# Two transformer blocks with hybrid attention, gated mixing and modulated feed-forward layers

A Trainium2 kernel in Tile, and a series of changes to it. Each change is traced through the code, then its result is given.

`block1` runs `attention1` and a ReLU feed-forward, and `block2` runs gated feed-forwards around `mix`; activations are held in SBUF as `[P, KT, T]` tiles, while `mix` also keeps its gates and a spill tile in DRAM. The float32 operands of the large products are split into a high and a low F32R part, and `mm3` or `mm3k` forms such a product as three matmuls per k tile. `wtile` streams weights by DMA through three slots each of `raw`, `wh` and `wl`, with the Scalar and Vector engines making the split. PSUM banks are handed out per role by cycling over a string of bank digits, and scratch tiles rotate by tag in `wk`, `sm` and `a2`. The scheduler derives all semaphores from tile accesses, so the code order of writers and readers and the release of slots decide correctness.

## The inputs

The reference program's inputs, by name, type and shape:

~~~text
x: float32 [1, 512, 1024]
meta_tokens: float32 [16, 1024]
norm_mix_w: float32 [1, 1024]
w_in: float32 [1, 1024, 2320]
w_gate_up: float32 [1, 16, 256]
b_gate: float32 [1, 256]
gla_norm_w: float32 [1, 128]
sinks: float32 [1, 8]
w_out: float32 [1, 1024, 1024]
norm_ff_w: float32 [1, 1024]
w_ff1: float32 [1, 1024, 4096]
w_ff2: float32 [1, 4096, 1024]
final_norm_w: float32 [1024]
c_2: float32 [1, 1024]
w_ada_2: float32 [1, 1024, 9216]
b_ada_2: float32 [1, 9216]
g_ff1_2: float32 [1, 1024]
w1_gate_2: float32 [1, 1024, 2816]
w1_up_2: float32 [1, 1024, 2816]
w1_down_2: float32 [1, 2816, 1024]
g_mix_2: float32 [1, 1024]
w_in_2: float32 [1, 1024, 7168]
lambda_q1_2: float32 [1, 64]
lambda_k1_2: float32 [1, 64]
lambda_q2_2: float32 [1, 64]
lambda_k2_2: float32 [1, 64]
g_subln_2: float32 [1, 128]
conv_w_2: float32 [1, 4, 1024]
conv_b_2: float32 [1, 1024]
w_mq_2: float32 [1, 4, 256, 256]
w_mk_2: float32 [1, 4, 256, 256]
w_mv_2: float32 [1, 4, 256, 256]
w_if_2: float32 [1, 3, 4, 256, 8]
b_if_2: float32 [1, 8]
ml_skip_2: float32 [1, 1024]
g_mlnorm_2: float32 [1, 1024]
w_proj_a_2: float32 [1, 1024, 1024]
w_proj_b_2: float32 [1, 1024, 1024]
w_out_2: float32 [1, 1024, 1024]
g_ff2_2: float32 [1, 1024]
w2_gate_2: float32 [1, 1024, 2816]
w2_up_2: float32 [1, 1024, 2816]
w2_down_2: float32 [1, 2816, 1024]
g_final_2: float32 [1024]
~~~

## The kernel

This version passes the check below. Parts that the changes do not touch are left out, as marked.

~~~python
import itertools
import numpy as np
from contextlib import ExitStack
import concourse.bass as bass
import concourse.tile as tile
from concourse import mybir
F32 = mybir.dt.float32
F32R = mybir.dt.float32r
I32 = mybir.dt.int32
U8 = mybir.dt.uint8
BF16 = mybir.dt.bfloat16
AF = mybir.ActivationFunctionType
ALU = mybir.AluOpType
AX = mybir.AxisListType
PSUM = bass.MemoryType.PSUM
P = 128
T = 512
D = 1024
KT = D // P
NB = T // P
NMETA = 16
NEG = -1.0e30
# ... lines 23 to 25 left out
FFN_CH = (8, 7, 7)
NPRE = 2
PS_A = dict(mm="01", ga="23", sw="4", pt="56", po="7")
MM5, AT2, PG1 = "01234", "56", "7"
PS_M = dict(mm="01", sc="456", pn="27", pt="3")
PS_D = dict(mm="01", pt="3", po="2")
MM6, AT6 = "014567", "23"
LG = 2
NQD = 2
PLAN = "q0 q1 p0 q3 p1 q2 g0 s0 s2 p2 g1 s1 p3 r3 g2 r2 g3 s3 r0 r1 o0 o1 o2 o3 t01 t23"
LOG1P = None
def log1p_coefs():
    n = 200
    x = (np.cos(np.pi * (np.arange(n) + 0.5) / n) + 1) / 2
    c = np.polynomial.chebyshev.Chebyshev.fit(x, np.log1p(x) / x, 8, domain=[0, 1])
    p = c.convert(kind=np.polynomial.Polynomial)
    return [float(v) for v in p.coef]
class Kern:
    def __init__(self, tc, I, O, ctx):
# ... lines 45 to 47 left out
        self.cst = ep(tc.tile_pool(name="cst", bufs=1))
        self.wp = ep(tc.tile_pool(name="wp", bufs=3))
        self.sm = ep(tc.tile_pool(name="sm", bufs=2))
        self.wk = ep(tc.tile_pool(name="wk", bufs=2))
        self.dr = ep(tc.tile_pool(name="dr", bufs=1, space=bass.MemoryType.DRAM))
        self.roles = None
        self.outer = ep(tc.tile_pool(name="pso", bufs=1, space=PSUM))
        ctx.callback(lambda: self.pse.close())
        self.load_consts()
    def dump(self, name, ap):
        if name in self.O:
            if ap.dtype != F32:
                ap = ap.bitcast(F32)
            self.nc.sync.dma_start(out=self.O[name], in_=ap)
    def load_consts(self):
        nc, c, I = self.nc, self.cst, self.I
        ld = nc.sync.dma_start
        def const(name, shape=None, dt=F32):
            ap = I[name]
            t = c.tile(list(shape or ap.shape), dt, name="c_" + name)
            ld(out=t, in_=ap)
            return t
        self.vecs = const("vecs")
        self.ones = c.tile([P, P], F32, name="ones")
        nc.vector.memset(self.ones, 1.0)
        nc.scalar.activation(out=self.sm.tile([P, 1], F32, name="warm", tag="warm", bufs=1), in_=self.ones[:, 0:1], func=AF.Copy)
    def vec(self, name, n=KT):
        o = VOFF[name]
        return self.vecs[:, o:o + n]
    def wtile(self, name, i, nk=KT, pieces=1, dst=None):
        nc, wp = self.nc, self.wp
        raw = wp.tile([P, KT, P], F32, name="raw", tag="raw", bufs=3)
        wh, wl = dst or (wp.tile([P, KT, P], F32R, name=t, tag=t, bufs=3) for t in ("wh", "wl"))
        flat = lambda t, s: t.rearrange("p k m -> p (k m)")[:, s]
        n = nk * P // pieces
        for j in range(pieces):
            s = slice(j * n, (j + 1) * n)
            nc.sync.dma_start(out=flat(raw, s), in_=self.I[name][i][:, s])
            self.split(flat(wh, s), flat(wl, s), flat(raw, s))
        return wh, wl
    def split(self, h, l, src):
        nc = self.nc
        nc.scalar.activation(out=h, in_=src, func=AF.Copy)
        nc.vector.tensor_tensor(out=l, in0=src, in1=h.bitcast(F32), op=ALU.subtract)
    def mm3(self, ps, wh, wl, xh, xl, nk=KT, order=None):
        mm = self.nc.tensor.matmul
        order = order or range(nk)
        for k in order:
            mm(ps, lhsT=wl[:, k], rhs=xh[:, k], start=(k == order[0]), stop=False)
            mm(ps, lhsT=wh[:, k], rhs=xl[:, k], start=False, stop=False)
            mm(ps, lhsT=wh[:, k], rhs=xh[:, k], start=False, stop=(k == order[-1]))
    def mm3k(self, ps, ah, al, bh, bl, k, last=KT - 1):
        mm = self.nc.tensor.matmul
        mm(ps, lhsT=al, rhs=bh, start=(k == 0), stop=False)
        mm(ps, lhsT=ah, rhs=bl, start=False, stop=False)
        mm(ps, lhsT=ah, rhs=bh, start=False, stop=(k == last))
    def tok_major(self, name, i0, xh, xl, extra=None):
        ps = [self.mmps() for _ in range(NB)]
        for k2 in range(4):
            wh, wl = self.wtile(name, i0 + k2)
            wh, wl = (w.rearrange("p (a b) m -> p a (b m)", a=2) for w in (wh, wl))
            for j in range(NB):
                s = slice(j * P, (j + 1) * P)
                for kk in range(2):
                    k = 2 * k2 + kk
                    self.mm3k(ps[j], xh[:, k, s], xl[:, k, s], wh[:, kk], wl[:, kk], k)
            if extra:
                for kk in range(2):
                    k = 2 * k2 + kk
                    self.mm3k(extra[2][:NMETA], extra[0][:, k], extra[1][:, k], wh[:, kk], wl[:, kk], k)
        return ps
    def psum(self, pairs=False, **banks):
        if not self.roles or self.pairs != pairs:
            if self.roles:
                self.pse.close()
            self.pse = ExitStack()
            self.inner = self.pse.enter_context(self.tc.tile_pool(name="psi", bufs=1, space=PSUM))
        self.pairs = pairs
        self.roles = {k: itertools.cycle(v) for k, v in banks.items()}
        self.bufs = {k: len(v) for k, v in banks.items()}
    def bank(self, role):
        b = next(self.roles[role])
        return (self.outer if b in "0123" else self.inner).tile([P, T], F32, name=role, tag="b" + b)
    def bank2(self, role):
        return self.inner.tile([P, 2, T], F32, name=role, tag="p" + next(self.roles[role]))
    def mmps(self):
        return self.bank("mm")
    def atps(self):
        return self.bank("at")
    def gemm(self, name, i, xh, xl, nk=KT, order=None, w=None):
        wh, wl = w or self.wtile(name, i, nk)
        ps = self.mmps()
        self.mm3(ps, wh, wl, xh, xl, nk, order)
        return ps
    def rsqrt(self, out, x, scale, eps):
        nc = self.nc
        p, n = x.shape
        v = self.sm.tile([P, n], F32, name="rs_v", tag=f"rs_v{n}")[:p]
        t = self.sm.tile([P, n], F32, name="rs_t", tag=f"rs_t{n}")[:p]
# ... lines 147 to 153 left out
    def ssq_add(self, st, src, k, scale=None):
        nc = self.nc
        n = src.shape[-1]
        kw = {} if scale is None else {"scale": scale}
        if k == 0:
            st["acc"] = self.wk.tile([P, T], F32, name="ssq", tag=st.get("tag", "ssq"), bufs=1)[:, :n]
            return nc.scalar.activation(out=st["acc"], in_=src, func=AF.Square, **kw)
        sq = self.wk.tile([P, T], F32, name="sq", tag="sq")[:, :n]
        nc.scalar.activation(out=sq, in_=src, func=AF.Square, **kw)
        if True:
            nc.vector.tensor_tensor(out=st["acc"], in0=st["acc"], in1=sq, op=ALU.add)
    def col_sums(self, st):
        ps = self.atps()
        nb = st["acc"].shape[-1] // P
        for i, a in enumerate((st["acc"],)):
            for j in range(nb):
                self.nc.tensor.matmul(ps[:, j:j + 1], lhsT=a[:, j * P:(j + 1) * P], rhs=self.ones[:, 0:1],
                                      start=(i == 0 and j == 0), stop=(j == nb - 1), skip_group_check=True)
        return ps[:, :nb]
    def bcast(self, rcol):
        nc = self.nc
        nb = rcol.shape[-1]
        dg = self.wk.tile([P, NB, P], F32, name="dg", tag="dg", bufs=1)[:, :nb]
        nc.vector.tensor_tensor(out=dg, in0=self.ident.unsqueeze(1).to_broadcast([P, nb, P]),
                                in1=rcol.unsqueeze(2).to_broadcast([P, nb, P]), op=ALU.mult)
        ps = self.atps()[:, :nb * P]
        nc.tensor.matmul(ps, lhsT=self.ones, rhs=dg.rearrange("p a b -> p (a b)"), start=True, stop=True)
        return ps
    def block1(self):
        nc, tc = self.nc, self.tc
        ld = nc.scalar.dma_start
        I = self.I
        mm = nc.tensor.matmul
        act = nc.scalar.activation
        V = nc.vector
        self.uh = self.cst.tile([P, KT, T], F32R, name="uh")
        self.ul = self.cst.tile([P, KT, T], F32R, name="ul")
        uh, ul = self.uh, self.ul
        with tc.tile_pool(name="a1", bufs=1) as ap:
            self.attention1(ap)
        self.rpe = ExitStack()
        self.res = self.rpe.enter_context(tc.tile_pool(name="rp", bufs=1)).tile([P, KT, T], F32, name="res")
# ... lines 196 to 202 left out
        for m in range(KT):
# ... lines 204 to 210 left out
            if m == 7:
                self.ada_start(self.ue.enter_context(tc.tile_pool(name="ada", bufs=1)))
        self.dump("h1", res)
        rc = self.sm.tile([P, NB], F32, name="rc", tag="rc")
        self.rsqrt(rc, self.col_sums(acc), 1.0 / D, EPS1)
        rp = self.bcast(rc)
        R = self.wk.tile([P, T], F32, name="R", tag="R", bufs=1)
        act(out=R, in_=rp, func=AF.Copy)
        with tc.tile_pool(name="hid", bufs=1) as hp:
            t0 = 0
            for ci, ch in enumerate(FF1_CH):
                hh = []
                for t in range(ch):
                    ps = self.gemm("w_ff1", t0 + t, vh, vl)
                    r = self.wk.tile([P, T], F32, name="r1", tag="e1")
                    V.scalar_tensor_tensor(out=r, in0=ps, scalar=0.0, in1=R, op0=ALU.max, op1=ALU.mult)
                    h = hp.tile([P, T], F32R, name="hh", tag="hh", bufs=11)
                    l = hp.tile([P, T], F32R, name="hl", tag="hl", bufs=11)
# ... lines 229 to 245 left out
    def ada_start(self, pool):
        nc = self.nc
        self.adp = pool
        self.mods = self.cst.tile([P, 72], F32, name="mods")
        self.sh, self.G = [None] * 3, [None] * 3
        self.ada_i = 0
        self.cb = pool.tile([P, D], F32, name="cb", bufs=1)
        nc.scalar.dma_start(out=self.cb, in_=self.I["c_row"].to_broadcast([P, D]))
        th = pool.tile([P, D], F32, name="cth", tag="adaw", bufs=2)
# ... lines 255 to 257 left out
    def ada_step(self, n=1):
        nc = self.nc
        for _ in range(n):
            i = self.ada_i
            if i >= 72:
                return
            w = self.adp.tile([P, D], F32, name="adaw", tag="adaw", bufs=2)
            nc.scalar.dma_start(out=w, in_=self.I["w_ada"][i])
            j = self.adp.tile([P, D], BF16, name="adaj", tag="adaj", bufs=1)
            ins = nc.vector.tensor_tensor_reduce(out=j, in0=w, in1=self.cb, scale=0.5, scalar=self.vec("b_ada_2", 72)[:, i:i + 1],
                                                 op0=ALU.mult, op1=ALU.add, accum_out=self.mods[:, i:i + 1])
            self.tc.keep_in_program_order(ins)
            self.ada_i += 1
    def ada_gain(self, i):
        V, c = self.nc.vector, self.cst
        mod = lambda j: self.mods[:, 8 * j:8 * j + 8]
        assert self.ada_i >= 24 * i + 16
        self.sh[i] = mod(3 * i)
        g = self.G[i] = c.tile([P, KT], F32, name=f"G{i}")
        V.scalar_tensor_tensor(out=g, in0=mod(3 * i + 1), scalar=1.0, in1=self.vec(("g_ff1_2", "g_mix_2", "g_ff2_2")[i]), op0=ALU.add, op1=ALU.mult)
        if i == 0:
            V.tensor_tensor(out=g, in0=g, in1=self.vec("final_norm_w"), op=ALU.mult)
    def ada_gate(self, i):
        mod = lambda j: self.mods[:, 8 * j:8 * j + 8]
        assert self.ada_i >= 24 * i + 24
        if i == 1:
            return mod(5)
        g = self.cst.tile([P, KT], F32, name=f"gt{i}")
        self.nc.vector.tensor_scalar(out=g, in0=mod(3 * i + 2), scalar1=0.5, scalar2=None, op0=ALU.mult)
        return g
    def second_set(self):
        up = self.ue.enter_context(self.tc.tile_pool(name="up", bufs=1))
        return tuple(up.tile([P, KT, T], F32R, name=n) for n in ("vh", "vl"))
    def boundary_tile(self, m):
        if m == 0:
            self.acc1, self.acc2 = {}, {"tag": "R2"}
        self.presplit(0, m, (self.uh, self.ul))
        self.ssq_add(self.acc1, self.res[:, m], m)
        self.ssq_add(self.acc2, self.res[:, m], m, scale=self.vec("final_norm_w")[:, m:m + 1])
        if m < 2 * NPRE:
            self.prebias("wgu1", m, 0)
    def boundary_scales(self):
        V = self.nc.vector
        sm = self.sm
        r1 = sm.tile([P, NB], F32, name="rc", tag="rc")
        self.rsqrt(r1, self.col_sums(self.acc1), 1.0 / D, EPS1)
        s2 = sm.tile([P, NB], F32, name="s2", tag="s2")
        V.tensor_tensor(out=s2, in0=self.col_sums(self.acc2), in1=r1, op=ALU.mult)
        V.tensor_tensor(out=s2, in0=s2, in1=r1, op=ALU.mult)
        r2 = sm.tile([P, NB], F32, name="r2", tag="r2")
# ... lines 308 to 310 left out
    def norm_scale(self, st):
        ps = self.col_sums(st)
        rc = self.sm.tile([P, NB], F32, name="rc", tag="rc")[:, :ps.shape[-1]]
        self.rsqrt(rc, ps, 1.0 / D, EPS2)
        return rc
    def presplit(self, i, k, dst):
        nc, g = self.nc, self.G[i][:, k:k + 1]
        nc.scalar.activation(out=dst[0][:, k], in_=self.res[:, k], func=AF.Copy, scale=g)
        nc.vector.scalar_tensor_tensor(out=dst[1][:, k], in0=self.res[:, k], scalar=g, in1=dst[0][:, k].bitcast(F32), op0=ALU.mult, op1=ALU.subtract)
    def prebias(self, name, j, i):
        nc, V = self.nc, self.nc.vector
        if j == 0:
            self.pb = self.sm.tile([P, 8], F32, name="pb", tag="pb")
        raw = self.wp.tile([P, KT, P], F32, name="raw", tag="raw", bufs=3)
        nc.sync.dma_start(out=raw.rearrange("p k m -> p (k m)"), in_=self.I[name][j])
        a = self.wk.tile([P, P], F32, name="pa", tag="pa")
# ... lines 327 to 332 left out
    def bcast_copy(self, rcol):
        Rp = self.bcast(rcol)
        R = self.wk.tile([P, T], F32, name="R", tag="R", bufs=1)
        self.nc.scalar.activation(out=R, in_=Rp, func=AF.Copy)
        return Rp, R
    def modulate(self, i, R, dst):
        V, act = self.nc.vector, self.nc.scalar.activation
        for k in range(KT):
            t = self.wk.tile([P, T], F32, name="ut", tag="e1")
            sh = self.sh[i][:, k:k + 1]
            V.scalar_tensor_tensor(out=t, in0=self.res[:, k], scalar=self.G[i][:, k:k + 1], in1=R, op0=ALU.mult, op1=ALU.mult)
            act(out=dst[0][:, k], in_=t, func=AF.Identity, bias=sh)
            V.scalar_tensor_tensor(out=dst[1][:, k], in0=t, scalar=sh, in1=dst[0][:, k].bitcast(F32), op0=ALU.add, op1=ALU.subtract)
    def ffn(self, n, i, scale, pre, u, each, ada=None, final=False):
        nc, V, act, mm = self.nc, self.nc.vector, self.nc.scalar.activation, self.nc.tensor.matmul
        res, wgu, wd = self.res, f"wgu{n}", f"wd{n}"
        with self.tc.tile_pool(name=f"hid_{n}", bufs=1) as hp:
            gt = None
            t0 = 0
            for ci, ch in enumerate(FFN_CH):
                hh = []
                def hidden(r):
                    h = hp.tile([P, T], F32R, name="hh", tag="hh", bufs=10)
                    l = hp.tile([P, T], F32R, name="hl", tag="hl", bufs=10)
                    self.split(h, l, r)
                    hh.append((h, l))
                for t in range(ch):
                    if ci == 0 and t < NPRE:
# ... lines 361 to 368 left out
                        r = self.wk.tile([P, T], F32, name="sg", tag="e1")
                        r2 = self.wk.tile([P, T], F32, name="su", tag="e2")
                        V.tensor_tensor(out=r, in0=pg, in1=R, op=ALU.mult)
                        act(out=r, in_=r, func=AF.Silu, bias=bg)
                        V.tensor_tensor(out=r2, in0=pu, in1=R, op=ALU.mult)
                        V.scalar_tensor_tensor(out=r, in0=r2, scalar=bu, in1=r, op0=ALU.add, op1=ALU.mult)
                        hidden(r)
                        if t == NPRE - 1 and len(rcol) > 1:
                            rp = self.bcast(rcol[1])
                            later = list(range(KT))
                        continue
                    pg = self.gemm(wgu, 2 * (t0 + t), *u)
                    pu = self.gemm(wgu, 2 * (t0 + t) + 1, *u)
                    r = self.wk.tile([P, T], F32, name="sg", tag="e1")
                    act(out=r, in_=pg, func=AF.Silu)
                    V.tensor_tensor(out=r, in0=pu, in1=r, op=ALU.mult)
                    hidden(r)
                    if ci == 0 and len(rcol) > 1:
                        for k in later[:2]:
                            self.tc.keep_in_program_order(V.scalar_tensor_tensor(
                                out=res[:, k], in0=res[:, k], scalar=self.vec("final_norm_w")[:, k:k + 1], in1=rp, op0=ALU.mult, op1=ALU.mult))
                        del later[:2]
                    if ada and ci == 1 and t < 6:
                        self.gate_weights(t)
                    if ada:
                        self.ada_step(1)
                if gt is None:
                    gt = self.ada_gate(i)
                if final and ci == len(FFN_CH) - 1:
                    ws = []
                    for c in range(2):
                        cs = slice(c * T // 2, (c + 1) * T // 2)
                        for m in range(KT):
                            if c == 0:
                                store = (t.rearrange("p k n -> p (k n)")[:, m % 4 * D:m % 4 * D + ch * P].rearrange("p (k n) -> p k n", k=ch)
                                         for t in (pre if m < 4 else u))
                                ws.append(self.wtile(f"{wd}_{ci}", m, ch, dst=tuple(store)))
                            wh, wl = ws[m]
                            ps = self.mmps()[:, :T // 2]
                            for k, (h, l) in enumerate(hh):
                                self.mm3k(ps, wh[:, k], wl[:, k], h[:, cs], l[:, cs], k, ch - 1)
                            V.scalar_tensor_tensor(out=res[:, m, cs], in0=ps, scalar=gt[:, m:m + 1], in1=res[:, m, cs], op0=ALU.mult, op1=ALU.add)
# ... lines 411 to 423 left out
    def block2(self):
        nc, tc, I = self.nc, self.tc, self.I
        V, act = nc.vector, nc.scalar.activation
        A, B = (self.uh, self.ul), (self.vh, self.vl)
        st = {}
        self.dump("x2", self.res)
        def each(m):
            if m == 0:
                self.ada_step(72)
                self.ada_gain(1)
            self.presplit(1, m, B)
            self.ssq_add(st, self.res[:, m], m)
            if m < 4:
                self.prebias("w_g", m, 1)
# ... lines 438 to 441 left out
        self.res = self.rpe.enter_context(tc.tile_pool(name="rp2", bufs=1)).tile([P, KT, T], F32, name="res2")
# ... lines 443 to 446 left out
        B = self.second_set()
# ... lines 448 to 460 left out
        def each3(m, c, cs):
            self.ssq_add(st3[c], res[:, m, cs], m)
            act(out=res[:, m, cs], in_=res[:, m, cs], func=AF.Copy, scale=gf[:, m:m + 1])
            if m < KT - 1:
                return
            Rp = self.bcast(self.norm_scale(st3[c]))
            for k in range(0, KT, 2):
                o = res[:, k:k + 2, cs]
                V.tensor_tensor(out=o, in0=o, in1=Rp.unsqueeze(1).to_broadcast([P, 2, T // 2]), op=ALU.mult)
                (nc.scalar if k % 4 else nc.sync).dma_start(out=self.O["out"][:, k:k + 2, cs], in_=o)
# ... lines 471 to 473 left out
    def mix(self, scale, pre):
        nc, tc, I = self.nc, self.tc, self.I
        V, act, mm, tr = nc.vector, nc.scalar.activation, nc.tensor.matmul, nc.tensor.transpose
        self.gates = [self.dr.tile([P, T], F32, name=f"gate{m}") for m in range(16)]
        self.spill = self.dr.tile([P, KT, T], F32, name="spill")
# ... lines 479 to 483 left out
        pb2 = self.sm.tile([P, 8], F32, name="pb2", tag="pb")
        V.tensor_scalar(out=pb2[:, :4], in0=pb[:, :4], scalar1=0.5, scalar2=None, op0=ALU.mult)
        for j in range(4):
            t = self.wk.tile([P, T], F32, name="tg_o", tag="e1")
# ... lines 488 to 494 left out
        with tc.tile_pool(name="g4", bufs=1) as g4:
            n = [0]
            def unit(dt=F32):
                n[0] += 1
                return g4.tile([P, 1032], dt, name=f"g4_{n[0]}", tag="g4", bufs=22)
            self.unit = unit
            cw = self.sm.tile([P, 40], F32, name="cw", tag="cw", bufs=1)
# ... lines 502 to 506 left out
            rjp = rj.enter_context(tc.tile_pool(name="rj", bufs=1))
            cgs = [rjp.tile([P, 16, 36], F32R, name=n) for n in ("cgh", "cgl")]
            with tc.tile_pool(name="m1", bufs=1) as m1:
                cg = self.cg.rearrange("p h (k c) -> p (h k) c", c=8)
                for j in (0, 8):
                    cgf = self.wk.tile([P, T], F32, name="cgf", tag="e1")[:, :288].rearrange("p (a b) -> p a b", a=8)
# ... lines 513 to 527 left out
            with tc.tile_pool(name="m1g", bufs=1) as m1:
# ... lines 529 to 534 left out
            with tc.tile_pool(name="m2", bufs=1) as m2:
                mkT = m2.tile([P, P], F32, name="maskT")
                nc.scalar.dma_start(out=mkT, in_=I["maskT"])
                gm = self.sm.tile([P, 16], F32, name="gm", tag="gm", bufs=1)
# ... lines 539 to 543 left out
            with tc.tile_pool(name="d", bufs=1) as dp:
# ... lines 545 to 559 left out
            with tc.tile_pool(name="mg", bufs=1) as mg:
                for m in range(KT):
                    r = []
                    for j, nm, y in ((1, "w_pb", self.yb), (0, "w_pa", self.ya)):
                        tg = mg.tile([P, T], F32, name="tg", tag="tg", bufs=6)
# ... lines 565 to 569 left out
                        t = self.wk.tile([P, T], F32, name="mt", tag=f"e{j + 1}")
# ... lines 571 to 577 left out
    def gate_tile(self, n, w=None):
        nc = self.nc
        for _ in range(n):
# ... lines 581 to 585 left out
            t = self.wk.tile([P, T], F32, name="tg_o", tag="R", bufs=1)
            nc.scalar.activation(out=t, in_=ps, func=AF.Tanh, scale=0.5)
            nc.scalar.dma_start(out=self.gates[m], in_=t)
    def ml_conv(self, h, m1, cw):
# ... lines 590 to 594 left out
        xs += [m1.tile([P, 2, T], F32R, name=n, tag=n, bufs=2) for n in ("xch", "xcl")]
        for i in range(2):
            m = 2 * h + i
            ps = self.gemm("w_xm", m, self.uh, self.ul)
            act(out=xm[:, i, 3:], in_=ps, func=AF.Copy)
            y = self.wk.tile([P, T], F32, name="cy", tag="e1")
            V.tensor_scalar(out=y, in0=xm[:, i, 3:], scalar1=cw[:, 24 + m:25 + m], scalar2=cw[:, 32 + m:33 + m], op0=ALU.mult, op1=ALU.add)
            for j in range(3):
                V.scalar_tensor_tensor(out=y, in0=xm[:, i, j:j + T], scalar=cw[:, 8 * j + m:8 * j + m + 1], in1=y, op0=ALU.mult, op1=ALU.add)
            th = self.wk.tile([P, T], F32, name="cth", tag="e2")
# ... lines 605 to 610 left out
    def gate_weights(self, step):
        nc, tr = self.nc, self.nc.tensor.transpose
        pair, part = divmod(step, 3)
        if step == 0:
            self.cg = self.cst.tile([P, 4, 32], F32, name="cg")
            wif = self.cst.tile([P, 24, 8], F32, name="wif")
            nc.sync.dma_start(out=wif, in_=self.I["w_if"])
            self.wif = [self.cst.tile([P, 24, 8], F32R, name=n) for n in ("wifh", "wifl")]
            self.split(*self.wif, wif)
        fh, fl = self.wif
        ps = self.mmps()
        h = 2 * pair + max(part - 1, 0)
        wh, wl = (t.rearrange("p (a b) m -> p a (b m)", b=2) for t in (self.wtile("wT_mqk", h) if part else self.wtile("wT_mv", pair)))
        for e in range(4):
            if part:
                n, j, i, last = 0, 8 * (e // 2) + 2 * h + e % 2, e, 3
            else:
                n, j, i, last = e // 2, 16 + 2 * (h + e // 2) + e % 2, e % 2, 1
            self.mm3k(ps[:8, 256 * n:256 * n + 256], fh[:, j], fl[:, j], wh[:, e], wl[:, e], i, last)
        n = 256 if part else T
        t = self.wk.tile([P, T], F32, name="cgT", tag="e1")[:8, :n]
        nc.scalar.activation(out=t, in_=ps[:8, :n], func=AF.Copy)
        pt = self.atps()
        for i in range(n // P):
            tr(pt[:, 8 * i:8 * i + 8], t[:, i * P:(i + 1) * P], self.ident[:8, :8])
        if part:
            nc.vector.tensor_copy(out=self.cg[:, h, :16], in_=pt[:, :16])
        else:
            nc.vector.tensor_copy(out=self.cg[:, h:h + 2, 16:], in_=pt[:, :32].rearrange("p (a b) -> p a b", a=2))
    def ml_qkv(self, h, xs):
        nc, V, act = self.nc, self.nc.vector, self.nc.scalar.activation
        wqk = self.wtile("w_mqk", h)
        if h % 2 == 0:
            self.wv = self.wtile("w_mv", h // 2)
        half = lambda t: t.rearrange("p (a b) -> p a b", a=2)[:, :, :T]
        q, k = half(self.unit()), half(self.unit())
        v = self.unit()[:, :4 * 257].rearrange("p (a b) -> p a b", a=4)
        nc.gpsimd.memset(v[:, :, 256:257], 1.0)
        for which, dst in enumerate((q, k)):
            for m in range(2):
                ps = self.mmps()
                for kt in range(2):
                    j = 4 * which + 2 * m + kt
                    self.mm3k(ps, wqk[0][:, j], wqk[1][:, j], xs[2][:, kt], xs[3][:, kt], kt, 1)
                if m == 0:
                    act(out=dst[:, m], in_=ps, func=AF.Copy)
                else:
                    V.tensor_copy(out=dst[:, m], in_=ps)
        wv = [w.rearrange("p (a b) m -> p a (b m)", b=2)[:, 2 * (h % 2):2 * (h % 2) + 2] for w in self.wv]
        for j2 in range(2):
            ps = self.mmps()
            for j in (2 * j2, 2 * j2 + 1):
                for kt in range(2):
                    s = slice(j * P, (j + 1) * P)
                    self.mm3k(ps[:, (j % 2) * 256:(j % 2 + 1) * 256], xs[0][:, kt, s], xs[1][:, kt, s], wv[0][:, kt], wv[1][:, kt], kt, 1)
            act(out=v[:, 2 * j2:2 * j2 + 2, :256], in_=ps.rearrange("p (a b) -> p a b", a=2), func=AF.Copy)
        self.q.append(q)
        self.k.append(k)
        self.v.append(v)
    def ml_gate_in(self, h, xs, cgs, pg):
        for kt in range(4):
            x = xs[2:4] if kt < 2 else xs[0:2]
            n = 4 * h + kt
            self.mm3k(pg[:36], cgs[0][:, n], cgs[1][:, n], x[0][:, kt % 2], x[1][:, kt % 2], n, 15)
    def ml_gates(self, m1, pg):
# ... lines 676 to 678 left out
        g = lambda nm: m1.tile([4, T], F32, name=nm)
# ... lines 680 to 686 left out
        X = m1.tile([36, T], F32, name="gX")
        nc.gpsimd.memset(X, 0.0)
        cm = sm.tile([4, 8], F32, name="cm", tag="cm", bufs=1)
# ... lines 690 to 701 left out
        def rest():
# ... lines 703 to 706 left out
            cols = sm.tile([P, NB, 4], F32, name="cols", tag="cols", bufs=1)
            V.tensor_copy(out=cols, in_=ptv[:, :, 0:4])
            em = sm.tile([P, NB, 4], F32, name="em", tag="em_", bufs=1)
            act(out=em, in_=ptv[:, :, 32:36], func=AF.Exp, scale=-1.0)
            RJ = m1.tile([4, 10, P], F32, name="RJ")
# ... lines 712 to 715 left out
            for j in range(NB):
# ... lines 717 to 720 left out
                for i in range(j + 1, NB):
                    V.tensor_scalar(out=RJ[:, o], in0=Mr[:, bl(i)], scalar1=d, scalar2=None, op0=ALU.add)
                    o += 1
                    if i < NB - 1:
                        nd = sm.tile([4, 1], F32, name="nd", tag="nd", bufs=6)
                        V.tensor_tensor(out=nd, in0=d, in1=bend(i), op=ALU.add)
                        d = nd
            self.rows = self.dr.tile([4, 10 * P], F32, name="rows")
# ... lines 729 to 731 left out
    def ml_head(self, h, m2, mkT, gm, cols, em):
# ... lines 733 to 735 left out
        W = m2.tile([P, 10, P], F32, name="W", tag="W", bufs=2)
        nc.sync.dma_start(out=W.rearrange("p a b -> p (a b)"), in_=self.rows[h:h + 1].to_broadcast([P, 10 * P]))
        sc = []
        for j in range(NB):
# ... lines 740 to 746 left out
            s = m2.tile([P, n], F32, name="sc", tag=f"sc{j}", bufs=1)
            V.scalar_tensor_tensor(out=s, in0=pk[:, :n], scalar=1.0 / 16, in1=w, op0=ALU.mult, op1=ALU.mult)
            sc.append(s)
        nt = m2.tile([P, NB, 257], F32, name="nt", tag="nt", bufs=1)
        for i in range(NB):
# ... lines 752 to 754 left out
            if i % 2:
                V.tensor_copy(out=nt[:, i], in_=pn[:, :257])
            else:
                act(out=nt[:, i], in_=pn[:, :257], func=AF.Copy)
        den = nt[:, :, 256]
        r = sm.tile([P, NB], F32, name="mr", tag="mr")
        V.scalar_tensor_tensor(out=r, in0=den, scalar=-1.0, in1=den, op0=ALU.mult, op1=ALU.max)
        V.tensor_tensor(out=r, in0=r, in1=em[:, :, h], op=ALU.max)
        V.reciprocal(out=r, in_=r)
        ss = sm.tile([P, NB], F32, name="ss", tag="ss")
        jk = self.wk.tile([P, T], F32, name="sq", tag="sq")
        for i in range(NB):
            act(out=jk[:, :256], in_=nt[:, i, :256], func=AF.Square, scale=r[:, i:i + 1], accum_out=ss[:, i:i + 1])
        rs = sm.tile([P, NB], F32, name="rs", tag="rs")
# ... lines 769 to 772 left out
        pos = [self.gemm("w_op", 2 * h + f, self.uh, self.ul) for f in range(2)]
        for f in range(2):
            m = 2 * h + f
            po = pos[f]
            th = self.wk.tile([P, T], F32, name="oth", tag="e2")
            act(out=th, in_=po, func=AF.Tanh, scale=0.5)
            sx = self.wk.tile([P, T], F32, name="sx", tag="e1")
            act(out=sx, in_=self.xc[h][:, f], func=AF.Copy, scale=gm[:, 8 + m:9 + m])
            pt = self.bank("pt")
            for i in range(NB):
                tr(pt[:, i * P:(i + 1) * P], nt[:, i, f * P:(f + 1) * P], self.ident)
# ... lines 784 to 789 left out
            if "yb" in self.O:
                nc.sync.dma_start(out=self.O["yb"][:, m], in_=sx)
    def va_half(self, i):
        act, V = self.nc.scalar.activation, self.nc.vector
# ... lines 794 to 804 left out
    def diff_lambda(self, dp):
        nc, V, act = self.nc, self.nc.vector, self.nc.scalar.activation
        lv = dp.tile([P, 4, 64], F32, name="lv")
        nc.scalar.dma_start(out=lv, in_=self.I["lam_row"].to_broadcast([P, 4, 64]))
        s = self.sm.tile([P, 4], F32, name="lam", tag="lam", bufs=1)
        jk = dp.tile([P, 64], F32, name="lj")
# ... lines 811 to 817 left out
    def diff_qk(self, h, c2, s2, gate=False):
# ... lines 819 to 821 left out
        for i, nm in enumerate(("w_qa", "w_ka")):
            ps = self.gemm(nm, h, self.uh, self.ul)
            t = self.wk.tile([P, T], F32, name="rt", tag="e1")
            ts = self.wk.tile([P, T], F32, name="rs_", tag="e2")
# ... lines 826 to 836 left out
    def diff_head(self, h, dp, qk, va, nlam, g8):
# ... lines 838 to 842 left out
        Z = sm.tile([P, NB, 2], F32, name="dZ", tag="dZ")
        rz = sm.tile([P, NB, 2], F32, name="drz", tag="drz")
        po = self.bank("po")
        ss = sm.tile([P, NB], F32, name="ss", tag="ss")
        jk = self.wk.tile([P, T], F32, name="sq", tag="sq")
        for i in (2, 3, 1, 0):
            n = (i + 1) * P
            mx = sm.tile([P, 2], F32, name="dmx", tag="dmx", bufs=4)
# ... lines 851 to 858 left out
            for c in range(2):
                p = dp.tile([P, T], F32, name=f"p{c}", tag=f"p{c}", bufs=2)
# ... lines 861 to 863 left out
            cf = sm.tile([P, 1], F32, name="cf", tag="cf", bufs=4)
# ... lines 865 to 869 left out
            aT = dp.tile([P, T], F32, name="aT", tag="aT", bufs=2)
# ... lines 871 to 879 left out
        rs = sm.tile([P, NB], F32, name="rs", tag="rs")
        self.rsqrt(rs, ss, 1.0 / P, EPS2)
        V.tensor_tensor(out=rs, in0=rs, in1=rz[:, :, 0], op=ALU.mult)
        on = dp.tile([P, NB, P], F32, name="on", tag="on", bufs=1)
# ... lines 884 to 894 left out
    def attention1(self, ap):
# ... lines 896 to 901 left out
        def const(name, dt=F32, pool=ap):
            t = pool.tile(list(I[name].shape), dt, name="c_" + name)
            ld(out=t, in_=I[name])
            return t
        self.psum(mm="01234", at="56", pm="7")
        sinks = self.vec("sinks", 8)
        wn = self.vec("norm_mix_w")
        mh = ap.tile([P, KT, NMETA], F32R, name="mh")
        ml = ap.tile([P, KT, NMETA], F32R, name="ml")
        acc = {}
        stk = ExitStack()
        bp = stk.enter_context(self.tc.tile_pool(name="bp", bufs=1))
        x = bp.tile([P, KT, T], F32, name="x")
        mt = bp.tile([P, KT, NMETA], F32, name="mt")
        msq = bp.tile([P, KT, NMETA], F32, name="msq")
        mw = bp.tile([P, KT, NMETA], F32, name="mw")
        psA = [self.mmps() for _ in range(4)]
        pmA = self.bank("pm")
        for k2 in range(4):
            if k2 == 1:
                nc.sync.dma_start(out=mt, in_=I["metaT"])
            nc.sync.dma_start(out=x[:, 2 * k2], in_=I["xT"][:, 2 * k2])
            wh, wl = self.wtile("wA", k2, pieces=1 + (k2 == 0))
            nc.sync.dma_start(out=x[:, 2 * k2 + 1], in_=I["xT"][:, 2 * k2 + 1])
            wh, wl = (w.rearrange("p (a b) m -> p a (b m)", a=2) for w in (wh, wl))
            if k2 == 1:
                V.tensor_tensor(out=mw, in0=mt, in1=wn.unsqueeze(2).to_broadcast([P, KT, NMETA]), op=ALU.mult)
                self.split(mh, ml, mw)
            for kk in range(2):
                k = 2 * k2 + kk
                act(out=uh[:, k], in_=x[:, k], func=AF.Copy, scale=wn[:, k:k + 1])
                V.scalar_tensor_tensor(out=ul[:, k], in0=x[:, k], scalar=wn[:, k:k + 1], in1=uh[:, k].bitcast(F32), op0=ALU.mult, op1=ALU.subtract)
                fs = lambda i: slice(i * P, (i + 1) * P)
                if k == 0:
                    for w, u, o in ((wh, uh, 1), (wh, ul, 0), (wl, uh, 0)):
# ... lines 937 to 949 left out
        self.ident = ident = self.cst.tile([P, P], F32, name="ident")
# ... lines 951 to 956 left out
        dmat = ap.tile([P, 9, P], F32R, name="dmat_r")
        lvl = ap.tile([P, 7, P], U8, name="lvl")
# ... lines 959 to 961 left out
        for i in range(4):
            ps = psA[i]
            if i == 0:
                rc = sm.tile([P, NB], F32, name="rc", tag="rc")
                self.rsqrt(rc, self.col_sums(acc), 1.0 / D, EPS1)
                rp = self.bcast(rc)
                R = ap.tile([P, T], F32, name="R1")
                act(out=R, in_=rp, func=AF.Copy)
                cosR = ap.tile([P, T], F32, name="cosR")
                sinR = ap.tile([P, T], F32, name="sinR")
                for tn, dst in (("cos1", cosR), ("sin1", sinR)):
                    tb = bp.tile([P, T], F32, name="tb", tag="tb")
# ... lines 974 to 978 left out
                rm = sm.tile([P, 1], F32, name="rm", tag="rm")
                self.rsqrt(rm[:NMETA], pm[:NMETA, 0:1], 1.0 / D, EPS1)
                gkT = ap.tile([P, 2, T], F32, name="gkT")
                gqT = ap.tile([P, 2, T], F32, name="gqT")
                kT = ap.tile([P, NMETA + T], F32, name="kT")
                svT = bp.tile([P, T], F32, name="svT")
# ... lines 985 to 991 left out
        mA = ap.tile([NMETA, T], F32, name="mA")
        act(out=mA, in_=pm[:NMETA], func=AF.Copy, scale=rm[:NMETA])
        kk = mA[:, 256:384].rearrange("p (g d) -> p g d", g=2)
        km = bp.tile([NMETA, P], F32, name="km")
# ... lines 996 to 999 left out
        t1 = ap.tile([NMETA, 2, 8], F32, name="t1")
        t2 = ap.tile([NMETA, 2, 8], F32, name="t2")
# ... lines 1002 to 1009 left out
        raw = bp.tile([P, KT, 16], F32, name="lr_f")
        nc.sync.dma_start(out=raw, in_=I["w_lr"])
        lh = ap.tile([P, KT, 16], F32R, name="lh")
        ll = ap.tile([P, KT, 16], F32R, name="ll")
# ... lines 1014 to 1016 left out
        lrT = bp.tile([17, T + NMETA], F32, name="lrT")
# ... lines 1018 to 1021 left out
        lrm = ap.tile([NMETA, 16], F32, name="lrm")
# ... lines 1023 to 1026 left out
        gh = ap.tile([P, NB + 1, 256], F32R, name="gh")
        gl = ap.tile([P, NB + 1, 256], F32R, name="gl")
# ... lines 1029 to 1031 left out
        for j in range(2):
            pz = self.atps()
            for b in range(2):
                n = 2 * j + b
                mm(pz[:, b * 256:(b + 1) * 256], lhsT=lrT[:, NMETA + n * P:NMETA + (n + 1) * P], rhs=wgu, start=True, stop=True)
            s = slice(2 * j, 2 * j + 2)
            self.logsig_split(pz, gh[:, s].rearrange("p a b -> p (a b)"), gl[:, s].rearrange("p a b -> p (a b)"))
        raw = bp.tile([P, 7, P], F32, name="lvl_f")
        ld(out=raw, in_=I["lvl"])
        V.tensor_copy(out=lvl, in_=raw)
        raw = bp.tile([P, 9, P], F32, name="dmat_f")
        ld(out=raw, in_=I["dmat"])
        act(out=dmat, in_=raw, func=AF.Copy)
        for i in range(2):
            ps = self.gemm("w_gq", i, uh, ul)
            V.scalar_tensor_tensor(out=gqT[:, i], in0=ps, scalar=0.125, in1=R, op0=ALU.mult, op1=ALU.mult)
        gv = ap.tile([P, NB, T], F32, name="gv")
        pm = self.bank("pm")
        psB = self.tok_major("wB", 0, uh, ul, (mh, ml, pm))
        for j in range(NB):
            act(out=gv[:, j], in_=psB[j], func=AF.Copy, scale=rc[:, j:j + 1])
        gvm = wk.tile([P, NB, P], F32, name="gvm", tag="dg", bufs=1).rearrange("p a b -> p (a b)")[:NMETA]
        act(out=gvm, in_=pm[:NMETA], func=AF.Copy, scale=rm[:NMETA])
        self.dump("gv", gv)
        pt = self.atps()
        for j in range(NB):
            tr(pt[:, j * P:(j + 1) * P], svT[:, j * P:(j + 1) * P], ident)
        svt = ap.tile([P, NB, P], F32, name="svt")
        act(out=svt.rearrange("p a b -> p (a b)"), in_=pt, func=AF.Copy)
        kW = ap.tile([P, 2, NMETA + 2 * P], F32, name="kW")
        for n in (2, 3):
            nc.gpsimd.tensor_copy(out=kW[:, n - 2, :NMETA], in_=kT[:, :NMETA])
            nc.gpsimd.tensor_copy(out=kW[:, n - 2, NMETA:], in_=kT[:, NMETA + (n - 1) * P:NMETA + (n + 1) * P])
        stk.close()
        a2 = stk.enter_context(self.tc.tile_pool(name="a2", bufs=2))
        sr = ap.tile([P, NB, T], F32, name="sr")
        self.psum(**PS_A)
        p1 = lambda c: self.gla_part1(c, a2, dmat, gh, gl, gkT, gqT, lvl)
        sw = lambda c: self.swa_block(c, ap, a2, kT, kW, qT, svt, mA, mask_w, sinks)
        self.qd = [ap.tile([P, 2, 2, 64], F32, name=f"qd{i}") for i in range(NQD)]
        for t in self.qd:
            nc.gpsimd.memset(t, 0.0)
        self.pair = ap.tile([P, 2], F32, name="pair")
        nc.gpsimd.memset(self.pair, 0.0)
        for b in range(2):
            nc.gpsimd.memset(self.pair[64 * b:64 * b + 64, b:b + 1], 1.0)
        wn05 = ap.tile([P, 1], F32, name="wn05")
        V.tensor_scalar(out=wn05, in0=self.vec("gla_norm_w", 1), scalar1=0.5, scalar2=None, op0=ALU.mult)
        go = lambda c, e, S: self.gla_out(c, a2, e, gv, S)
        gate = lambda *cc: self.gla_gate(cc, gv, sr, wn05)
        S = self.gla_meta(ap, a2, dmat, gh, gl, mA, gvm)
        V.tensor_scalar(out=cosR, in0=cosR, scalar1=0.125, scalar2=None, op0=ALU.mult)
        V.tensor_scalar(out=sinR, in0=sinR, scalar1=0.125, scalar2=None, op0=ALU.mult)
        qT = ap.tile([P, 4, T], F32, name="qT")
        def query(i):
            ps = self.gemm("w_sq", i, uh, ul)
            self.rope1(qT[:, i], ps, cosR, sinR, ap)
        def rgate(i):
            ps = self.gemm("w_gr", i, uh, ul)
            rr = wk.tile([P, T], F32, name="rr", tag="e1")
            th = wk.tile([P, T], F32, name="th", tag="e2")
            V.tensor_tensor(out=rr, in0=ps, in1=R, op=ALU.mult)
            act(out=th, in_=rr, func=AF.Tanh, scale=0.5)
            V.scalar_tensor_tensor(out=sr[:, i], in0=th, scalar=1.0, in1=rr, op0=ALU.add, op1=ALU.mult)
# ... lines 1096 to 1118 left out
    def logsig_split(self, z, gh, gl):
        V, act = self.nc.vector, self.nc.scalar.activation
        q, n = z.shape
        e = self.wk.tile([P, T], F32, name="ls_e", tag="e1")[:q, :n]
        p = self.wk.tile([P, T], F32, name="ls_p", tag="e2")[:q, :n]
        act(out=e, in_=z, func=AF.Abs)
        act(out=e, in_=e, func=AF.Exp, scale=-1.0)
        self.log1p_poly(p, e)
        V.scalar_tensor_tensor(out=p, in0=z, scalar=0.0, in1=p, op0=ALU.min, op1=ALU.subtract)
        self.split(gh, gl, p)
    def log1p_poly(self, p, e):
        V = self.nc.vector
        co = log1p_coefs()
        V.tensor_scalar(out=p, in0=e, scalar1=co[-1], scalar2=None, op0=ALU.mult)
        for cf in co[-2::-1]:
            V.scalar_tensor_tensor(out=p, in0=p, scalar=cf, in1=e, op0=ALU.add, op1=ALU.mult)
    def rope1(self, out, ps, cosR, sinR, pool):
        nc, V = self.nc, self.nc.vector
        t = self.wk.tile([P, T], F32, name="rp_t", tag="e1")
        ts = self.wk.tile([P, T], F32, name="rp_s", tag="e2")
# ... lines 1139 to 1145 left out
    def state_ps(self, ktok, v, kp):
        ps = self.bank("ga")
        for ft in range(2):
            self.nc.tensor.matmul(ps[:, ft * 256:(ft + 1) * 256], lhsT=ktok[:, ft * P:(ft + 1) * P], rhs=v[:, ft * 256:(ft + 1) * 256], start=True, stop=True)
        return ps
    def gla_meta(self, ap, a2, dmat, gh, gl, mA, gvm):
# ... lines 1152 to 1154 left out
        dm = ap.tile([NMETA, NMETA], F32R, name="dm16")
# ... lines 1156 to 1158 left out
        e = self.wk.tile([P, T], F32, name="em", tag="sq")[:NMETA, :256]
# ... lines 1160 to 1162 left out
        self.S = [ap.tile([P, 2, 256], F32, name=f"S{i}") for i in range(2)]
        for t in self.S:
            nc.gpsimd.memset(t, 0.0)
        S = self.S[0]
# ... lines 1167 to 1172 left out
    def gla_part1(self, c, a2, dmat, gh, gl, gkT, gqT, lvl):
# ... lines 1174 to 1177 left out
        E = a2.tile([P, 2, 9, P], F32, name="E", tag="E")
# ... lines 1179 to 1186 left out
        dl = a2.tile([P, 2], F32, name="dl", tag="dl")
# ... lines 1188 to 1191 left out
        A = a2.tile([P, 4, P], F32, name="A", tag="A")
        pa = self.bank("ga")
        qk = self.wk.tile([P, T], F32, name="qk", tag="sq")[:, :256].rearrange("p (f i) -> p f i", f=2)
# ... lines 1195 to 1215 left out
    def gla_out(self, c, a2, part1, gv, S):
# ... lines 1217 to 1226 left out
        if c < NB - 1:
# ... lines 1228 to 1230 left out
            kt = a2.tile([P, 256], F32, name="kt", tag="kt")
# ... lines 1232 to 1240 left out
    def gla_gate(self, cc, gv, sr, wn05):
# ... lines 1242 to 1244 left out
        ss = self.sm.tile([P, n], F32, name="ss", tag=f"ss{n}")
        for i, c in enumerate(cc):
            sq = self.wk.tile([P, T], F32, name="sq", tag="sq").rearrange("p (a b) -> p a b", a=4)
            for h in range(4):
                act(out=sq[:, h], in_=gv[:, c, h * P:(h + 1) * P], func=AF.Square, accum_out=ss[:, 4 * i + h:4 * i + h + 1])
        rs = self.sm.tile([P, n], F32, name="rs", tag=f"rs{n}")
        self.rsqrt(rs, ss, 1.0 / P, EPS1)
        for i, c in enumerate(cc):
# ... lines 1253 to 1258 left out
            og = self.wk.tile([P, T], F32, name="og", tag="e1").rearrange("p (a b) -> p a b", a=4)
            V.scalar_tensor_tensor(out=og, in0=pt.rearrange("p (h t) -> p h t", h=4), scalar=wn05, in1=sr[:, :, cs], op0=ALU.mult, op1=ALU.mult)
            self.split(self.uh[:, 0:4, cs], self.ul[:, 0:4, cs], og)
    def swa_block(self, n, ap, a2, kT, kW, qT, svt, mA, mask_w, sinks):
# ... lines 1263 to 1266 left out
        W = NMETA + (P if n == 0 else 2 * P)
# ... lines 1268 to 1272 left out
        mx = self.sm.tile([P, 8], F32, name="mx", tag="mx")
        nmx = self.sm.tile([P, 8], F32, name="nmx", tag="nmx")
        Z = self.sm.tile([P, 8], F32, name="Z", tag="Z")
        pg = []
        for g in range(2):
            p = a2.tile([P, 4, NMETA + 2 * P], F32, name="p", tag="p")
# ... lines 1279 to 1288 left out
            es = self.sm.tile([P, 4], F32, name="es", tag="es")
# ... lines 1290 to 1299 left out
        for g in range(2):
# ... lines 1301 to 1304 left out
            for j, (v, nk, off) in enumerate(parts):
# ... lines 1306 to 1308 left out
                pT = a2.tile([P, T], F32, name="pT", tag="pT", bufs=2)
# ... lines 1310 to 1314 left out
    def swa_out(self, n, o):
        cs = slice(n * P, (n + 1) * P)
        self.split(self.uh[:, 4:8, cs], self.ul[:, 4:8, cs], o)
def body(tc, I, O, stop=None):
    with ExitStack() as ctx:
        k = Kern(tc, I, O, ctx)
        nc = k.nc
        k.block1()
        k.block2()
VLIST = [("norm_mix_w", 8), ("norm_ff_w", 8), ("final_norm_w", 8), ("g_ff1_2", 8), ("g_mix_2", 8), ("g_ff2_2", 8),
# ... lines 1325 to 1330 left out
VN = _o
def pack(w):
    k, m = w.shape
    return np.ascontiguousarray(w.reshape(k // P, P, m // P, P).transpose(2, 1, 0, 3).reshape(m // P, P, k))
def kmajor(w):
    k, m = w.shape
    return np.ascontiguousarray(w.reshape(k // P, P, m).transpose(1, 0, 2))
def kstream(w):
    k, m = w.shape
    return np.ascontiguousarray(w.reshape(k // 256, 2, P, m).transpose(0, 2, 1, 3).reshape(k // 256, P, 2 * m))
def interleave(a, b):
    return np.ascontiguousarray(np.stack([a, b], 1).reshape((-1,) + a.shape[1:]))
# ... lines 1343 to 1450 left out
def kernel(**inputs):
# ... lines 1452 to 1455 left out
    I = {k: nc.dram_tensor("in_" + k, v.shape, mybir.dt.from_np(v.dtype), kind="ExternalInput").ap() for k, v in ins.items()}
    O = {"out": nc.dram_tensor("out_y", (P, KT, T), F32, kind="ExternalOutput").ap()}
# ... lines 1458 to 1463 left out
~~~

## The check

Each version is built for the chip and then run in the instruction-level simulator with its race detector on. The run must end, and the outputs must be finite and agree with the reference within bounds. A version can fail by a data race (a PSUM bank conflict among them), a semaphore race, a deadlock, NaN or inf, wrong values, a read of memory that it has not written, or a refusal by the build. The simulator fills memory that was never written with NaN and refuses most reads of bytes that still belong to an earlier tile. Tile gives a tile its slot at its first write; tiles of one tag take their slots in the order in which the code first writes them, while other ready work may be reordered; a deadlock over slots is found when the kernel is built.

## Change 1, to the kernel above

~~~diff
--- before.py
+++ after.py
@@ -32,7 +32,7 @@
 MM6, AT6 = "014567", "23"
 LG = 2
 NQD = 2
-PLAN = "q0 q1 p0 q3 p1 q2 g0 s0 s2 p2 g1 s1 p3 r3 g2 r2 g3 s3 r0 r1 o0 o1 o2 o3 t01 t23"
+PLAN = "q0 q1 q3 p0 p1 q2 g0 s0 p2 g1 s2 s1 p3 r3 g2 g3 s3 r0 r2 r1 o0 o1 o2 o3 t01 t23"
 LOG1P = None
 def log1p_coefs():
     n = 200
~~~

The change reorders PLAN: q3 moves ahead of p0, s2 moves behind p2 and g1, and r2 moves behind g3, s3 and r0. Two things are to be checked: whether each step still comes after every step whose tiles it reads, and whether the rotating a2 tiles, qd buffers and PSUM banks can be freed in the new order without a step waiting on a later one.

`query(i)` writes `qT[:, i]`, and `sw` is handed `qT`; the new string has q0 q1 q3 q2 before s0. `rgate(i)` writes `sr[:, i]`, and `gate` is handed `sr`; r3 r0 r2 r1 stand before t01. Both helpers read `uh` and `ul` through `gemm`, while `swa_out` and `gla_gate` overwrite parts of them with `self.split`; the o and t tokens come after every q and r. The p and g tokens read p0 p1 g0 p2 g1 p3 g2 g3. Every reader stands behind its writers.

`a2` has `bufs=2`, and `NQD = 2`. At most two chunks are open between their p and their g, because p2 follows g0 and p3 follows g1. `PS_A` gives the q and r gemms banks 0 and 1, and `rope1` or the `rr` multiply reads each bank inside its own step, so q3 and r2 carry no bank onward. p2 and g1, now ahead of s2, use `a2` tags `E`, `dl`, `A` and `kt` and roles `ga="23"`, `pt="56"` and `po="7"`; s2 uses `p` and `pT`, the role `sw="4"` and the same `pt` and `po`, whose banks each step's own copies read. No request waits on a later step.

Verdict: it passes the check.

Result: the version passed the check.

## Change 2, to the kernel above

~~~diff
--- before.py
+++ after.py
@@ -160,15 +160,17 @@
             return nc.scalar.activation(out=st["acc"], in_=src, func=AF.Square, **kw)
         sq = self.wk.tile([P, T], F32, name="sq", tag="sq")[:, :n]
         nc.scalar.activation(out=sq, in_=src, func=AF.Square, **kw)
-        if True:
+        if k == KT - 1:
+            st["last"] = sq
+        else:
             nc.vector.tensor_tensor(out=st["acc"], in0=st["acc"], in1=sq, op=ALU.add)
     def col_sums(self, st):
         ps = self.atps()
         nb = st["acc"].shape[-1] // P
-        for i, a in enumerate((st["acc"],)):
+        for i, a in enumerate((st["acc"], st["last"])):
             for j in range(nb):
                 self.nc.tensor.matmul(ps[:, j:j + 1], lhsT=a[:, j * P:(j + 1) * P], rhs=self.ones[:, 0:1],
-                                      start=(i == 0 and j == 0), stop=(j == nb - 1), skip_group_check=True)
+                                      start=(i == 0 and j == 0), stop=(i == 1 and j == nb - 1), skip_group_check=True)
         return ps[:, :nb]
     def bcast(self, rcol):
         nc = self.nc
@@ -388,7 +390,7 @@
                             self.tc.keep_in_program_order(V.scalar_tensor_tensor(
                                 out=res[:, k], in0=res[:, k], scalar=self.vec("final_norm_w")[:, k:k + 1], in1=rp, op0=ALU.mult, op1=ALU.mult))
                         del later[:2]
-                    if ada and ci == 1 and t < 6:
+                    if ada and ci == 1 and t < 4:
                         self.gate_weights(t)
                     if ada:
                         self.ada_step(1)
@@ -608,35 +610,32 @@
             self.split(xs[2][:, i], xs[3][:, i], xc[:, i])
         self.xc.append(xc)
         return xs
-    def gate_weights(self, step):
+    def gate_weights(self, h):
         nc, tr = self.nc, self.nc.tensor.transpose
-        pair, part = divmod(step, 3)
-        if step == 0:
+        if h == 0:
             self.cg = self.cst.tile([P, 4, 32], F32, name="cg")
             wif = self.cst.tile([P, 24, 8], F32, name="wif")
             nc.sync.dma_start(out=wif, in_=self.I["w_if"])
             self.wif = [self.cst.tile([P, 24, 8], F32R, name=n) for n in ("wifh", "wifl")]
             self.split(*self.wif, wif)
+        ps = self.mmps()
+        wide = lambda w: [t.rearrange("p (a b) m -> p a (b m)", b=2) for t in w]
+        wqk = wide(self.wtile("wT_mqk", h))
+        if h % 2 == 0:
+            self.wTv = wide(self.wtile("wT_mv", h // 2))
         fh, fl = self.wif
-        ps = self.mmps()
-        h = 2 * pair + max(part - 1, 0)
-        wh, wl = (t.rearrange("p (a b) m -> p a (b m)", b=2) for t in (self.wtile("wT_mqk", h) if part else self.wtile("wT_mv", pair)))
-        for e in range(4):
-            if part:
-                n, j, i, last = 0, 8 * (e // 2) + 2 * h + e % 2, e, 3
-            else:
-                n, j, i, last = e // 2, 16 + 2 * (h + e // 2) + e % 2, e % 2, 1
-            self.mm3k(ps[:8, 256 * n:256 * n + 256], fh[:, j], fl[:, j], wh[:, e], wl[:, e], i, last)
-        n = 256 if part else T
-        t = self.wk.tile([P, T], F32, name="cgT", tag="e1")[:8, :n]
-        nc.scalar.activation(out=t, in_=ps[:8, :n], func=AF.Copy)
+        for i in range(4):
+            j = 8 * (i // 2) + 2 * h + i % 2
+            self.mm3k(ps[:8, :256], fh[:, j], fl[:, j], wqk[0][:, i], wqk[1][:, i], i, 3)
+        for i in range(2):
+            j, e = 16 + 2 * h + i, 2 * (h % 2) + i
+            self.mm3k(ps[:8, 256:], fh[:, j], fl[:, j], self.wTv[0][:, e], self.wTv[1][:, e], i, 1)
+        t = self.wk.tile([P, T], F32, name="cgT", tag="e1")[:8]
+        nc.scalar.activation(out=t, in_=ps[:8], func=AF.Copy)
         pt = self.atps()
-        for i in range(n // P):
+        for i in range(4):
             tr(pt[:, 8 * i:8 * i + 8], t[:, i * P:(i + 1) * P], self.ident[:8, :8])
-        if part:
-            nc.vector.tensor_copy(out=self.cg[:, h, :16], in_=pt[:, :16])
-        else:
-            nc.vector.tensor_copy(out=self.cg[:, h:h + 2, 16:], in_=pt[:, :32].rearrange("p (a b) -> p a b", a=2))
+        nc.vector.tensor_copy(out=self.cg[:, h], in_=pt[:, :32])
     def ml_qkv(self, h, xs):
         nc, V, act = self.nc, self.nc.vector, self.nc.scalar.activation
         wqk = self.wtile("w_mqk", h)
@@ -770,10 +769,9 @@
         V.tensor_tensor(out=rs, in0=rs, in1=r, op=ALU.mult)
         for i in range(NB):
             V.tensor_scalar(out=nt[:, i, :256], in0=nt[:, i, :256], scalar1=rs[:, i:i + 1], scalar2=None, op0=ALU.mult)
-        pos = [self.gemm("w_op", 2 * h + f, self.uh, self.ul) for f in range(2)]
         for f in range(2):
             m = 2 * h + f
-            po = pos[f]
+            po = self.gemm("w_op", m, self.uh, self.ul)
             th = self.wk.tile([P, T], F32, name="oth", tag="e2")
             act(out=th, in_=po, func=AF.Tanh, scale=0.5)
             sx = self.wk.tile([P, T], F32, name="sx", tag="e1")
~~~

The change hands the last square to col_sums as st["last"], does gate_weights in one step per head with wTv shared by two heads, and issues each w_op gemm inside ml_head's loop. Two things are to be checked: whether the sq slot under st["last"] stays held until col_sums without blocking later sq tiles, and whether wTv keeps its wh and wl slots until the odd head without a deadlock.

In `ssq_add`, tile 0 starts `st["acc"]`, tiles 1 to 6 are added, and tile 7 stays in `st["last"]`. `col_sums` reads both. Only its first matmul has `start`, which clears the bank's written-bits, so the other columns overwrite in round one and add in round two, as the Trainium skill's page "PSUM — Partial Sum Buffer" states. Tag `sq` has 2 slots, and `boundary_tile` at m = 7 fills both, for `acc1` and `acc2`. The two `col_sums` in `boundary_scales` need `acc`, `last`, `self.ones` and an `at` bank but no further `sq` tile, so both slots come free.

Tags `wh` and `wl` have 3 slots, and `gate_weights(0)` leaves `wT_mv` in one. Before the odd head's use, two `wgu` tiles and one `wT_mqk` tile pass through the other two, each freed by its own matmuls. `gate_weights(1)` then reads `self.wTv` for the last time, before `gate_weights(2)` requests the next. Calls 0 to 3 fill all of `cg`. In `ml_head` the two `po` tiles alternate over `mm="01"`, each freed by its Tanh.

Verdict: it passes the check.

Result: the version passed the check.

## Change 3, on top of change 2

~~~diff
--- before.py
+++ after.py
@@ -769,9 +769,10 @@
         V.tensor_tensor(out=rs, in0=rs, in1=r, op=ALU.mult)
         for i in range(NB):
             V.tensor_scalar(out=nt[:, i, :256], in0=nt[:, i, :256], scalar1=rs[:, i:i + 1], scalar2=None, op0=ALU.mult)
+        pos = [self.gemm("w_op", 2 * h + f, self.uh, self.ul) for f in range(2)]
         for f in range(2):
             m = 2 * h + f
-            po = self.gemm("w_op", m, self.uh, self.ul)
+            po = pos[f]
             th = self.wk.tile([P, T], F32, name="oth", tag="e2")
             act(out=th, in_=po, func=AF.Tanh, scale=0.5)
             sx = self.wk.tile([P, T], F32, name="sx", tag="e1")
~~~

The change issues both w_op gemms of a head in ml_head before the loop over f and keeps their PSUM tiles in pos. Two things are to be checked: whether both mm banks can stay held by pos until their Tanh reads without blocking an mmps() tile needed first, and whether the two wtile calls find raw, wh and wl slots that earlier matmuls release.

Each `gemm` call takes one `mmps()` bank, and `PS_M` lists `mm="01"`, so the two entries of `pos` sit in two different banks. `act(out=th, in_=po, func=AF.Tanh, scale=0.5)` needs only its finished product and an `e2` slot, of which `wk` has 2. The next `mm` tile in the cycle falls on the bank of `pos[0]`, whose Tanh opens the first pass; the one after falls on the bank of `pos[1]`. Each Tanh depends on work issued before it, so both banks drain.

`raw`, `wh` and `wl` have 3 slots each. A `raw` tile is free once the Copy and the subtract of `split` have read it, and a `wh`/`wl` pair is free after the 24 matmuls of its `mm3`. Those matmuls read `self.uh` and `self.ul`, which are already written. The long-held `self.wv` is read in `ml_qkv`, which `mix` calls inside the `m1` block, and that block precedes the `m2` block that `ml_head` draws on. `wTv` was last read in `gate_weights(3)`. Every earlier slot holder is therefore released by earlier code.

Verdict: it passes the check.

Result: the version passed the check.

## Change 4, on top of change 1

~~~diff
--- before.py
+++ after.py
@@ -160,7 +160,9 @@
             return nc.scalar.activation(out=st["acc"], in_=src, func=AF.Square, **kw)
         sq = self.wk.tile([P, T], F32, name="sq", tag="sq")[:, :n]
         nc.scalar.activation(out=sq, in_=src, func=AF.Square, **kw)
-        if True:
+        if k == KT - 1:
+            st["last"] = sq
+        else:
             nc.vector.tensor_tensor(out=st["acc"], in0=st["acc"], in1=sq, op=ALU.add)
     def col_sums(self, st):
         ps = self.atps()
~~~

The change makes ssq_add store the last square in st["last"] instead of adding it to st["acc"], and leaves col_sums as it was. Two things are to be checked: whether the column sums that col_sums returns cover the squares of all KT tiles, and whether the sq slot behind st["last"] is released in time for later tiles of that tag.

`ssq_add` now writes `st["acc"]` at k = 0, adds the squares for k = 1 to 6, and at k = 7, which is `KT - 1`, only stores the tile in `st["last"]`. `col_sums` still loops over `(st["acc"],)`, so its matmuls read one tile and nothing reads `st["last"]`. The column sums cover 7 of 8 channel tiles, 896 of 1024 channels, while `rsqrt` still gets `1.0 / D`.

The `sq` tile behind `st["last"]` has the Square activation as its only accessor. A Python reference does not hold a slot, so it is released after that write and the two-slot tag keeps rotating.

The first place decides. In `each3` the factor `Rp` comes from `norm_scale(st3[c])` and multiplies `res` directly before the output DMA. With squares spread evenly, a sum of 7/8 makes the inverse root too large by sqrt(8/7), about 6.9 per cent, and nothing normalises afterwards. The same loss enters the earlier norms that call `col_sums`, so the output is wrong far beyond rounding.

Verdict: it gives wrong values.

Result: the version gave wrong values.

~~~text
output 0 (1, 512, 1024): relative error 1.662e-01 (under 2e-2 is asked for); farthest at (0, 365, 725): 1.6091779470443726 for 5.892426490783691
~~~

## Change 5, to the kernel above

~~~diff
--- before.py
+++ after.py
@@ -770,10 +770,9 @@
         V.tensor_tensor(out=rs, in0=rs, in1=r, op=ALU.mult)
         for i in range(NB):
             V.tensor_scalar(out=nt[:, i, :256], in0=nt[:, i, :256], scalar1=rs[:, i:i + 1], scalar2=None, op0=ALU.mult)
-        pos = [self.gemm("w_op", 2 * h + f, self.uh, self.ul) for f in range(2)]
         for f in range(2):
             m = 2 * h + f
-            po = pos[f]
+            po = self.gemm("w_op", m, self.uh, self.ul)
             th = self.wk.tile([P, T], F32, name="oth", tag="e2")
             act(out=th, in_=po, func=AF.Tanh, scale=0.5)
             sx = self.wk.tile([P, T], F32, name="sx", tag="e1")
~~~

The change drops the pos list in ml_head and issues each w_op gemm inside the loop over f, just before its Tanh. Two things are to be checked: whether each po is read before its mm bank is written again, and whether the second gemm, now behind the first pass's transposes and output work, can get its wtile slots and bank without a circular wait.

`PS_M` gives `mm="01"`. The gemm of f = 0 takes one of these banks and the gemm of f = 1 takes the other. Directly after each gemm, `act(out=th, in_=po, func=AF.Tanh, scale=0.5)` reads `po` into an SBUF tile. A later `mm` tile on the same bank has the same tag with `bufs=1`, so its first matmul waits for the release that depends on this Tanh. Each `po` is read before its bank is rewritten.

The first pass's transposes read `nt` and `self.ident` and write the bank of `pt="3"`; `th` and `sx` sit in tags `e2` and `e1` with 2 slots each. None of this reads the second gemm's product. The second gemm needs a `raw`, a `wh` and a `wl` slot out of 3 each: the first gemm's weights occupy one of each, and its own split and 24 matmuls free them. Its bank is the one the first pass does not use, last held by a tile read earlier in the code. All of its waits point backwards, so no circle closes, and `m` still selects weight and output alike.

Verdict: it passes the check.

Result: the version passed the check.

## Change 6, on top of change 1

~~~diff
--- before.py
+++ after.py
@@ -388,7 +388,7 @@
                             self.tc.keep_in_program_order(V.scalar_tensor_tensor(
                                 out=res[:, k], in0=res[:, k], scalar=self.vec("final_norm_w")[:, k:k + 1], in1=rp, op0=ALU.mult, op1=ALU.mult))
                         del later[:2]
-                    if ada and ci == 1 and t < 6:
+                    if ada and ci == 1 and t < 4:
                         self.gate_weights(t)
                     if ada:
                         self.ada_step(1)
~~~

The change lowers the bound on t in ffn, so that gate_weights is called for steps 0 to 3 instead of 0 to 5. Two things are to be checked: whether the steps that still run write every part of self.cg that mix reads, and whether the wtile, mmps and atps tiles of the second chunk still rotate without a deadlock.

The version it starts from splits `gate_weights` into six steps by `divmod(step, 3)`. Step 0 writes `cg[:, 0:2, 16:]`, step 1 writes `cg[:, 0, :16]`, step 2 writes `cg[:, 1, :16]`, and step 3, with pair 1 and part 0, writes `cg[:, 2:4, 16:]`. Steps 4 and 5 would write `cg[:, 2, :16]` and `cg[:, 3, :16]`; with `t < 4` neither is called.

`mix` views the tile as `"p h (k c) -> p (h k) c"` with `c=8`, giving 16 rows, four per head, and goes over them with `for j in (0, 8)`. Rows 0 to 7 belong to heads 0 and 1 and are complete. The group at j = 8 covers rows 8 to 15, of which 8, 9, 12 and 13 were never written. On a chip those bytes would be stale and spoil the gates of all four heads.

The rotation holds: each step takes one `wtile`, one `mmps()` and one `atps()` tile, and its own matmuls, copy and transposes free them. The build succeeds, and the read of `cg` in `mix` meets unwritten memory.

Verdict: it reads memory that it has not written, or goes out of bounds.

Result: the version read memory that it had not written, or went out of bounds.

~~~text
RuntimeError: Attempt to read data for sbuf tensor cg_5913 (id: 824) accessed memory that's partially uninitialized
~~~
